# A change to a kernel

A Trainium2 kernel in Tile for eight cores. Each change is traced through the code before it is run; then its result is given, and at the end why.

## The inputs

From the reference program:

~~~python
D_MODEL = 2048
BATCH = 1
SEQ = 256
DEPTH = 1
EPS = 1e-6
N_BRANCH = 3
BRANCH_WIDTH = D_MODEL // 4
SGU_GROUPS = 8
SGU_GROUP_DIM = BRANCH_WIDTH // SGU_GROUPS
SGU_CHUNK = 128
MOBA_HEADS = 8
MOBA_HEAD_DIM = BRANCH_WIDTH // MOBA_HEADS
MOBA_BLOCK = 256
MOBA_TOPK = 3
MOBA_QBLOCK = 64
POOL_WINDOWS = (2, 4, 8, 16)
POOL_GROUPS = 4
POOL_GROUP_DIM = BRANCH_WIDTH // POOL_GROUPS
IN_SPLIT_POINTS = tuple(BRANCH_WIDTH * i for i in range(1, 7))
IN_WIDTH = 6 * BRANCH_WIDTH + N_BRANCH * D_MODEL
D_FF = 11 * D_MODEL // 4
CONV_WIDTH = 3
N_MOD = 6
kernel_name = "hybrid_sgu_moba_pool_block"
_first_inputs = setup_float32
_narrow_inputs = setup_float32
~~~

The reference program's inputs, by name, type and shape, before any split over the cores:

~~~text
x: bfloat16 [1, 256, 2048]
c: bfloat16 [1, 2048]
g_pre_mix: bfloat16 [1, 2048]
g_post_mix: bfloat16 [1, 2048]
g_pre_ffn: bfloat16 [1, 2048]
g_post_ffn: bfloat16 [1, 2048]
w_ada: bfloat16 [1, 2048, 12288]
b_ada: bfloat16 [1, 12288]
w_in: bfloat16 [1, 2048, 9216]
b_in: bfloat16 [1, 9216]
sgu_norm_g: bfloat16 [1, 512]
sgu_w: bfloat16 [1, 8, 128, 128]
sgu_b: bfloat16 [1, 8, 128]
pool_w: bfloat16 [1, 4, 128, 128]
pool_scale: bfloat16 [1, 512]
w_sgu_out: bfloat16 [1, 512, 2048]
w_moba_out: bfloat16 [1, 512, 2048]
w_pool_out: bfloat16 [1, 512, 2048]
w_out: bfloat16 [1, 2048, 2048]
w_up: bfloat16 [1, 2048, 11264]
w_conv: bfloat16 [1, 3, 11264]
b_conv: bfloat16 [1, 11264]
w_down: bfloat16 [1, 5632, 2048]
~~~

## The kernel

This version passes the check below. Parts that the changes do not touch are left out, as marked.

~~~python
import ml_dtypes
import numpy as np
import concourse.bass as bass
from concourse import mybir
F32 = mybir.dt.float32
BF = mybir.dt.bfloat16
ACT = mybir.ActivationFunctionType
ALU = mybir.AluOpType
AX = mybir.AxisListType
EPS = 1e-6
ALL = ("core_a", "core_b", "hbm")
GROUPS = [list(range(8))]
def input_shard_spec():
    return {
        "w_sgu_out": (None, None, ALL),
        "w_moba_out": (None, None, ALL),
        "w_pool_out": (None, None, ALL),
        "w_out": (None, ALL, None),
        "w_down": (None, ALL, None),
        "sgu_w": (None, ALL, None, None),
        "sgu_b": (None, ALL, None),
        "sgu_norm_g": (None, ALL),
    }
def _const_tables():
# ... lines 25 to 42 left out
    bf = ml_dtypes.bfloat16
    return ident.astype(bf), np.concatenate([keep, dist], axis=1).astype(bf), core.reshape(1024, 385).astype(bf)
def kernel(tc, ins, outs):
    nc = tc.nc
    V, S, G, T = nc.vector, nc.scalar, nc.gpsimd, nc.tensor
# ... lines 48 to 50 left out
    core_t = nc.inline_tensor(core_np, name="own_core_tbl")
    x = ins["x"][0]
    w_ada, w_in, w_up, w_down = ins["w_ada"][0], ins["w_in"][0], ins["w_up"][0], ins["w_down"][0]
    b_in, b_ada = ins["b_in"][0], ins["b_ada"][0]
    with (
        tc.sbuf_pool(name="sb", bufs=1) as sb,
        tc.sbuf_pool(name="wk", bufs=2) as wk,
        tc.sbuf_pool(name="wr", bufs=6) as wr,
        tc.sbuf_pool(name="wf", bufs=6) as wf,
        tc.sbuf_pool(name="wc", bufs=6) as wc,
        tc.psum_pool(name="ps", bufs=8) as pp,
    ):
        def bank(shape, dt=F32, name="bank"):
            return pp.tile(shape, dt, name=name, tag="bank")
        chain = []
        def load(out, in_, window=1150000):
            d = nc.sync.dma_start(out=out, in_=in_)
            size = 2 * int(np.prod(out.shape))
            i, total = len(chain), size
            while i and total + chain[i - 1][1] <= window:
                i -= 1
                total += chain[i][1]
            if i:
                tc.add_manual_dep(
                    d.ins, chain[i - 1][0].ins.name,
                    mybir.DependencyInfo(mybir.DependencyClass.Sync, mybir.DependencyReason.DATA),
                    reason="few loads in flight",
                )
            chain.append((d, size))
            return d
        bigA = sb.tile([128, 4096], BF, name="bigA")
        bigB = sb.tile([128, 4096], BF, name="bigB")
        xg = bigA[:].rearrange("p (r f) -> p r f", r=8)
        rs = [bigA[:, 2048 * h : 2048 * h + 2048].rearrange("p (r f) -> p r f", r=8) for h in range(2)]
        y_r = [
            [bigB[:, 512 * (4 * h + b) : 512 * (4 * h + b) + 512].rearrange("p (i f) -> p i f", i=4) for b in range(3)]
# ... lines 87 to 90 left out
        modg1 = sb.tile([128, 8, 4], F32, name="modg1")
        modg2a = sb.tile([128, 8, 2], F32, name="modg2a")
        modg2b = sb.tile([128, 8, 4], F32, name="modg2b")
        modg3 = sb.tile([128, 8, 2], F32, name="modg3")
        st_r = [sb.tile([128, 8, 6], F32, name=f"st_r{h}") for h in range(2)]
        pr_r = [sb.tile([128, 8, 64], BF, name=f"pr_r{h}") for h in range(2)]
        outs_sh = [bigA, bigB, modg1, modg2a, modg2b, modg3, *st_r, *pr_r]
        wa1 = [wr.tile([128, 8, 256], BF, name=f"wa1_{i}", tag="ring") for i in range(4)]
        wb = [sb.tile([128, 8, 384], BF, name=f"wb{i}", tag=f"wb{i}") for i in range(2)]
        wgt = [[sb.tile([128, 8, 256], BF, name=f"wgt{b}{kk}", tag=f"big{2 * b + kk}") for kk in range(2)] for b in range(3)]
        wbr = [sb.tile([128, 4, 256], BF, name=f"wbr{b}") for b in range(2)]
        wpo = sb.tile([128, 4, 256], BF, name="wpo")
        wou = sb.tile([128, 2, 2048], BF, name="wou", tag="wou")
        hT = sb.tile([128, 16, 256], BF, name="hT", tag="hT")
        xo = sb.tile([128, 512], BF, name="xo")
        xres = [sb.tile([128, 256], BF, name=f"xres{h}") for h in range(2)]
        idt = sb.tile([128, 128], BF, name="idt")
        msk = sb.tile([128, 384], BF, name="msk")
        cort = sb.tile([128, 385], BF, name="cort")
        rows1 = sb.tile([128, 128], BF, name="rows1")
        rows2 = sb.tile([8, 704], BF, name="rows2")
        rows3 = sb.tile([9, 256], BF, name="rows3")
        sgw = sb.tile([128, 128], BF, name="sgw")
        plw = sb.tile([128, 4, 128], BF, name="plw")
        brow = sb.tile([1, 384], BF, name="brow")
        gbc = sb.tile([128, 64], BF, name="gbc")
        gp8 = sb.tile([8, 2, 256], BF, name="gp8")
# ... lines 118 to 120 left out
        with tc.collective(replica_groups=GROUPS, shared_outs=[t[:] for t in outs_sh], sems=24) as cc, tc.manual_schedule():
            sem_i = [0]
            def send(pieces, dst, **pat):
                sem = cc.sems[sem_i[0]]
                sem_i[0] += 1
                total = 0
                for o, i in pieces:
                    total += cc.remote_dma_broadcast_einops(o, i, remote_sem=sem, **pat)
                cc.wait_inc(sem, total, acquire=[dst])
            def rows_of(ap):
                return ap.rearrange("(r p) -> r p", p=128)
            V.memset(rows1[:], 0.0)
            mhalf = sb.tile([128, 1], F32, name="mhalf")
            V.memset(mhalf[:], -0.5)
            ones = sb.tile([1, 128], BF, name="ones")
            V.memset(ones[:], 1.0)
            pid_sp = nc.sync.partition_id()
            S.dma_start(out=idt[:], in_=ident_t[:, :])
            S.dma_start(out=rows1[0:16, :], in_=rows_of(ins["c"][0]))
            S.dma_start(out=wpo[:], in_=ins["w_pool_out"][0].rearrange("(g p) n -> p g n", p=128))
            S.dma_start(out=rows1[16:32, :], in_=rows_of(ins["g_pre_mix"][0]))
            S.dma_start(out=wbr[0][:], in_=ins["w_sgu_out"][0].rearrange("(p i) n -> p i n", i=4))
            G.dma_start(out=rows1[32:36, :], in_=rows_of(ins["pool_scale"][0]))
            G.dma_start(out=rows1[36:37, :], in_=ins["sgu_b"][0])
            nc.sync.dma_start(
                out=xo[:], in_=x[bass.ds(pid_sp * 32, 32), :].rearrange("t (q f) -> (t q) f", q=4)
            )
            def load_k(t, w, kk, col, n):
                for j in range(2):
                    r0 = 1024 * kk + 512 * j
                    load(
                        t[:, 4 * j : 4 * j + 4, :],
                        w[r0 : r0 + 512, bass.ds(pid_sp * n + col, n)].rearrange("(k p) n -> p k n", p=128),
                    )
            for kk in range(2):
                for m in range(2):
                    load_k(wa1[2 * kk + m], w_ada, kk, 2048 * m, 256)
            for kk in range(2):
                load_k(wb[kk], w_in, kk, 0, 384)
            for b in range(3):
                for kk in range(2):
                    load_k(wgt[b][kk], w_in, kk, 3072 + 2048 * b, 256)
            load(wbr[1][:], ins["w_moba_out"][0].rearrange("(p i) n -> p i n", i=4))
            for n in range(2):
                for k in range(2):
                    load(
                        wou[:, k, 1024 * n : 1024 * n + 1024],
                        ins["w_out"][0, 128 * k : 128 * k + 128, 1024 * n : 1024 * n + 1024],
                    )
            wa2 = []
            for m in (2, 4, 3):
                for kk in range(2):
                    t = wr.tile([128, 8, 256], BF, name=f"wa2_{m}{kk}", tag="ring")
                    load_k(t, w_ada, kk, 2048 * m, 256)
                    wa2.append(t)
            def load_ffn():
                tags = {"A2": "wb0", "B2": "wb1", "A3": "hT", "B3": "wou"}
                for i in range(4):
                    for half, nm in ((0, "A"), (1, "B")):
                        key = f"{nm}{i}"
                        wu[key] = sb.tile([128, 4, 768 - 64 * half], BF, name="wu" + key, tag=tags.get(key, "wu" + key))
                    for j in range(2):
                        for half, nm in ((0, "A"), (1, "B")):
                            r0 = 512 * i + 256 * j
                            load(
                                wu[f"{nm}{i}"][:, 2 * j : 2 * j + 2, 0:704],
                                w_up[r0 : r0 + 256, bass.ds(pid_sp * 704 + 5632 * half, 704)].rearrange(
                                    "(k p) n -> p k n", p=128
                                ),
                            )
                for i in range(6):
                    wd.append(sb.tile([128, 2048], BF, name=f"wd{i}", tag=f"big{i}"))
                load(wd[5][64:128, :], w_down[640:704, :])
                for i in range(5):
                    for n in range(2):
                        s = slice(1024 * n, 1024 * n + 1024)
                        load(wd[i][:, s], w_down[128 * i : 128 * i + 128, s])
                for kk in range(2):
                    t = wr.tile([128, 8, 256], BF, name=f"wa3_{kk}", tag="ring")
                    load_k(t, w_ada, kk, 2048 * 5, 256)
                    wa3.append(t)
            wu, wd, wa3 = {}, [], []
            pid_g = nc.gpsimd.partition_id()
            G.dma_start(out=rows3[0:6, :], in_=b_ada.rearrange("(m n) -> m n", m=6)[:, bass.ds(pid_g * 256, 256)])
            G.dma_start(
                out=rows3[6:9, :], in_=b_in[3072:9216].rearrange("(m n) -> m n", m=3)[:, bass.ds(pid_g * 256, 256)]
            )
            G.dma_start(out=rows1[40:56, :], in_=rows_of(ins["g_pre_ffn"][0]))
            pid_v = nc.vector.partition_id()
            grp = sb.tile([128, 48], F32, name="grp")
            V.tensor_reduce(grp[:, 0:16], ident.rearrange("p (t q) -> p t q", q=8), AX.X, ALU.add)
            V.tensor_reduce(grp[:, 16:48], ident.rearrange("p (t q) -> p t q", q=4), AX.X, ALU.add)
            blk = sb.tile([128, 16, 8], F32, name="blk")
            blk4 = sb.tile([128, 32, 4], F32, name="blk4")
            V.tensor_scalar(
                blk4[:], grp[:, 16:48].rearrange("p (t o) -> p t o", o=1).broadcast_to([128, 32, 4]), 1.0 / 2048.0, None, ALU.mult
            )
            V.tensor_scalar(
                blk[:], grp[:, 0:16].rearrange("p (t o) -> p t o", o=1).broadcast_to([128, 16, 8]), 1.0 / 2048.0, None, ALU.mult
            )
            perm = sb.tile([128, 128], BF, name="perm")
            V.tensor_copy(perm[:].rearrange("p (t q) -> p t q", q=8), ident.rearrange("p (q t) -> p t q", q=8))
            sel = sb.tile([8, 16, 8], BF, name="sel")
            V.tensor_copy(sel[:], idt[0:8, 0:8].rearrange("p (o q) -> p o q", o=1).broadcast_to([8, 16, 8]))
            def rstd_of(var_ap, name):
                ve = wk.tile([128, 1], F32, name="ve", tag="ve_" + name)
                V.tensor_scalar(ve[:], var_ap, EPS, None, ALU.add)
                r = wk.tile([128, 1], F32, name=name, tag=name)
                G.tensor_tensor(r[:], ve[:], mhalf[:], ALU.pow)
                return r
            def token_rstd(src, name, block, width):
                junk = wk.tile([128, width], BF, name="jk", tag="jk")
                s = wk.tile([128, 1], F32, name="s", tag="s_" + name)
                S.activation(junk[:], src, ACT.Square, accum_out=s[:])
                pm = bank([128, 1])
                T.matmul(pm[:], block, s[:], start=True, stop=True)
                return rstd_of(pm[:], name)
            r = token_rstd(xo[:], "rx", blk4[:].rearrange("p t q -> p (t q)"), 512)
            xn = sb.tile([128, 512], BF, name="xn")
            V.tensor_scalar(xn[:], xo[:], r[:, 0:1], None, ALU.mult)
            px = bank([128, 4, 128], BF)
            for i in range(4):
                T.transpose(px[:, i, :], xn[:, 128 * i : 128 * i + 128], ident)
            xs = sb.tile([128, 512], BF, name="xs")
            V.tensor_copy(
                xs[:].rearrange("p (q i t) -> p q i t", q=4, i=4), px[:].rearrange("p i (t q) -> p q i t", q=4)
            )
            send([(xg, xs[:])], xg, repeat="R p f -> S p R f")
            tp = bank([128, 128], BF)
            T.transpose(tp[:], rows1[:], ident)
            vec = sb.tile([128, 56], F32, name="vec")
            V.tensor_copy(vec[:], tp[:, 0:56])
            gpre, psc, sgb, gpre2 = vec[:, 16:32], vec[:, 32:36], vec[:, 36:37], vec[:, 40:56]
            th = sb.tile([128, 16], F32, name="th")
            S.activation(th[:], vec[:, 0:16], ACT.Tanh, scale=0.5)
            cnd = sb.tile([128, 16], F32, name="cnd")
            V.scalar_tensor_tensor(cnd[:], th[:], 1.0, vec[:, 0:16], ALU.add, ALU.mult)
            cond = sb.tile([128, 16], BF, name="cond")
            V.tensor_scalar(cond[:], cnd[:], 0.5, None, ALU.mult)
            t3 = bank([128, 2, 10], BF)
            for e in range(2):
                T.transpose(t3[:, e, 0:9], rows3[:, 128 * e : 128 * e + 128], idt[0:9, 0:9])
            vec3 = sb.tile([128, 9, 2], F32, name="vec3")
            V.tensor_copy(vec3[:].rearrange("p m e -> p e m"), t3[:, :, 0:9])
            bgh = sb.tile([128, 6], F32, name="bgh")
            V.tensor_scalar(bgh[:], vec3[:, 6:9, :].rearrange("p m e -> p (m e)"), 0.5, None, ALU.mult)
            for g in range(4):
                S.activation(wpo[:, g, :], wpo[:, g, :], ACT.Copy, scale=psc[:, g : g + 1])
            pb = [sb.tile([128, 22, 64], BF, name=f"pb{h}") for h in range(2)]
            G.dma_start(out=brow[:], in_=b_in[bass.ds(pid_g * 384, 384)].rearrange("(o n) -> o n", o=1))
            G.dma_start(out=cort[:], in_=core_t[bass.ds(pid_g * 128, 128), :])
            G.dma_start(out=gbc[:], in_=ins["sgu_norm_g"][0].rearrange("(o n) -> o n", o=1).broadcast_to([128, 64]))
            for h in range(2):
                G.memset(pb[h][:], 0.0)
            def warm_up(n):
                warm = bank([128, 256])
                for _ in range(n):
                    T.matmul(warm[:], ident, xs[:, 0:256], start=True, stop=True)
            warm_up(10)
            def gemv(parts, dst):
                pm = bank([128, 2 * len(parts)])
                last = (1, len(parts) - 1, 1, 7)
                for kk in range(2):
                    for i, (tiles, m) in enumerate(parts):
                        for e in range(2):
                            for k in range(8):
                                T.matmul(
                                    pm[:, 2 * i + e : 2 * i + e + 1],
                                    tiles[kk][:, k, 128 * e : 128 * e + 128],
                                    cond[:, 8 * kk + k : 8 * kk + k + 1],
                                    start=(kk, i, e, k) == (0, 0, 0, 0),
                                    stop=(kk, i, e, k) == last,
                                )
                for i, (tiles, m) in enumerate(parts):
                    V.tensor_tensor(dst[:, 2 * i : 2 * i + 2], pm[:, 2 * i : 2 * i + 2], vec3[:, m, :], ALU.add)
            ml1 = sb.tile([128, 4], F32, name="ml1")
            gemv([((wa1[0], wa1[2]), 0), ((wa1[1], wa1[3]), 1)], ml1)
            send([(modg1[:], ml1[:])], modg1[:], repeat="R p f -> S p R f")
            for n in range(3):
                G.dma_start(
                    out=(msk, sgw, plw)[n][:],
                    in_=(mask_t[:, :], ins["sgu_w"][0, 0], ins["pool_w"][0].rearrange("g (p r) d -> (g p) r d", r=4))[n],
                )
            for n in range(2):
                G.dma_start(out=gp8[:, n, :], in_=ins[("g_post_mix", "g_post_ffn")[n]][0].rearrange("(q f) -> q f", q=8))
            for h in range(2):
                G.dma_start(
                    out=xres[h][:], in_=x[bass.ds(pid_g * 16 + 128 * h, 16), :].rearrange("t (q f) -> (t q) f", q=8)
                )
            G.dma_start(
                out=rows2[0:6, :],
                in_=ins["w_conv"][0].rearrange("v (a n) -> (v a) n", a=2)[:, bass.ds(pid_g * 704, 704)],
            )
            G.dma_start(
                out=rows2[6:8, :], in_=ins["b_conv"][0].rearrange("(a n) -> a n", a=2)[:, bass.ds(pid_g * 704, 704)]
            )
            warm_up(22)
            a1 = sb.tile([128, 8, 2], F32, name="a1")
            V.scalar_tensor_tensor(
# ... lines 320 to 329 left out
            sec = [sb.tile([128, 6, 64], BF, name=f"sec{h}") for h in range(2)]
            qT = sb.tile([64, 256], BF, name="qT")
            kT = sb.tile([64, 256], BF, name="kT")
            gu_g = [sb.tile([128, 64], F32, name=f"gug{h}") for h in range(2)]
            gu_b = [sb.tile([128, 64], F32, name=f"gub{h}") for h in range(2)]
            gvv = [sb.tile([128, 2, 64], F32, name=f"gvv{h}") for h in range(2)]
# ... lines 336 to 349 left out
            def sections(h):
                for s in (1, 0, 2, 3, 5, 4):
                    V.tensor_copy(sec[h][:, s, :], pr_r[h][:, bass.ds((pid_v + 8 * s) // 6, 1), :].rearrange("p o f -> p (o f)"))
                    if s == 1:
                        S.activation(gvv[h][:, 1, :], sec[h][:, 1, :], ACT.Gelu_apprx_tanh)
                    if s == 0:
                        S.activation(gvv[h][:, 0, :], sec[h][:, 0, :], ACT.Gelu_apprx_tanh)
            def sgu_stats(h):
                st = sb.tile([128, 6], F32, name=f"st{h}")
                V.bn_stats(st[:], gvv[h][:, 1, :])
                send([(st_r[h][:], st[:])], st_r[h][:], repeat="R p f -> S p R f")
            def sgu_gates(h):
                V.tensor_tensor(gu_g[h][:], gvv[h][:, 0, :], gbc[:], ALU.mult)
                V.tensor_scalar(gu_b[h][:], gvv[h][:, 0, :], sgb, None, ALU.mult)
            def share_y(h, b, src):
                send([(y_r[h][b], src)], y_r[h][b], repeat="R (p i) f -> S (R p) i f", sizes={"i": 4, "p": 16})
            def qk(h):
                tok = slice(128 * h, 128 * h + 128)
                pq = bank([128, 128], BF)
                T.transpose(pq[:], sec[h][:, 2:4, :].rearrange("p s n -> p (s n)"), ident)
                V.tensor_scalar(qT[:, tok], pq[0:64, :], 0.125, None, ALU.mult)
                V.tensor_copy(kT[:, tok], pq[64:128, :])
            def pool_branch(h):
                po = bank([64, 128])
                if h == 0:
                    T.matmul(po[:], sec[0][:, 5, :], cort[:, 0:128], start=True, stop=True)
                else:
                    T.matmul(po[:], sec[0][:, 5, :], cort[:, 128:256], start=True, stop=False)
                    T.matmul(po[:], sec[1][:, 5, :], cort[:, 256:384], start=False, stop=True)
                yp = sb.tile([64, 128], BF, name=f"yp{h}")
                V.tensor_copy(yp[:], po[:])
                share_y(h, 2, yp[:])
            def moba_scores(h):
                n = 128 * (h + 1)
                sc = bank([128, 256])
                T.matmul(sc[:, 0:n], qT[:, 128 * h : 128 * h + 128], kT[:, 0:n], start=True, stop=True)
                lg = wf.tile([128, 256], F32, name="lg", tag="f1k")
                V.scalar_tensor_tensor(lg[:, 0:n], dist[:, 256 - n : 256], slope[:, 0:1], sc[:, 0:n], ALU.mult, ALU.add)
                mx = wk.tile([128, 1], F32, name="mx", tag="mx")
                V.tensor_reduce(mx[:], lg[:, 0:n], AX.X, ALU.max, negate=True)
                ex = wf.tile([128, 256], F32, name="ex", tag="f1k")
                sm = wk.tile([128, 1], F32, name="sm", tag="sm")
                S.activation(ex[:, 0:n], lg[:, 0:n], ACT.Exp, bias=mx[:, 0:1], accum_out=sm[:])
                return ex, sm
            def moba_probs(h, ex, sm):
                n = 128 * (h + 1)
                ri = wk.tile([128, 1], F32, name="ri", tag="ri")
                V.reciprocal(ri[:], sm[:])
                pr = wk.tile([128, 256], BF, name="pr", tag="pr")
                V.tensor_scalar(pr[:, 0:n], ex[:, 0:n], ri[:, 0:1], None, ALU.mult)
                ptp = bank([128, 2, 128], BF)
                for a in range(h + 1):
                    T.transpose(ptp[:, a, :], pr[:, 128 * a : 128 * a + 128], ident)
                pT = wk.tile([128, 2, 128], BF, name="pT", tag="pT")
                V.tensor_copy(pT[:, 0 : h + 1, :], ptp[:, 0 : h + 1, :])
                return pT
            def moba_values(h, pT):
                ov = bank([64, 128])
                for a in range(h + 1):
                    T.matmul(ov[:], sec[a][:, 4, :], pT[:, a, :], start=a == 0, stop=a == h)
                ym = sb.tile([64, 128], BF, name=f"ym{h}")
                V.tensor_copy(ym[:], ov[:])
                share_y(h, 1, ym[:])
            def sgu_norm(h):
                mv = wk.tile([128, 2], F32, name="mv", tag="mv")
                V.bn_aggr(mv[:], st_r[h][:].rearrange("p r f -> p (r f)"))
                r = rstd_of(mv[:, 1:2], "rv")
                vn = wk.tile([128, 64], BF, name="vn", tag="vn")
                V.tensor_scalar(vn[:], gvv[h][:, 1, :], mv[:, 0:1], r[:, 0:1], ALU.subtract, ALU.mult)
                return vn
            def sgu_mix(h, vn):
                mx = bank([128, 64])
                T.matmul(mx[:], sgT[:], vn[:], start=True, stop=True)
                y1 = wk.tile([128, 64], F32, name="y1", tag="y1")
                V.tensor_tensor(y1[:], mx[:], gu_g[h][:], ALU.mult)
                y2 = wk.tile([128, 64], BF, name="y2", tag="y2")
                V.tensor_tensor(y2[:], y1[:], gu_b[h][:], ALU.add)
                return y2
            def sgu_send(h, y2):
                yt = bank([64, 128], BF)
                T.transpose(yt[:], y2[:], ident)
                ys = sb.tile([64, 128], BF, name=f"ys{h}")
                V.tensor_copy(ys[:], yt[:])
                share_y(h, 0, ys[:])
            gt = [sb.tile([128, 2, 256], BF, name=f"gt{b}") for b in range(3)]
            def gate(b, c, h0=0, nh=2):
                tok = slice(128 * h0, 128 * (h0 + nh))
                pg = bank([128, 128 * nh])
                for k in range(16):
                    T.matmul(
                        pg[:], wgt[b][k // 8][:, k % 8, 128 * c : 128 * c + 128], hT[:, k, tok], start=k == 0, stop=k == 15
                    )
                S.activation(gt[b][:, c, tok], pg[:], ACT.Tanh, bias=bgh[:, 2 * b + c : 2 * b + c + 1], scale=0.5)
            plT = sb.tile([128, 4, 128], BF, name="plT")
            wpp = sb.tile([128, 4, 256], BF, name="wpp")
            sgT = sb.tile([128, 128], BF, name="sgT")
            slope = sb.tile([128, 1], F32, name="slope")
            def sgu_weights():
                tq = bank([128, 128], BF)
                T.transpose(tq[:], sgw[:], ident)
                V.tensor_tensor(sgT[:], tq[:], keep, ALU.mult)
            def pool_transposes():
                tl = bank([128, 4, 128], BF)
                for i in range(4):
                    T.transpose(tl[:, i, :], plw[:, i, :], ident)
                V.tensor_copy(plT[:], tl[:])
            def pool_weights():
                for i2 in range(2):
                    pw = bank([128, 2, 256])
                    for i in range(2):
                        for g in range(4):
                            T.matmul(
                                pw[32 * g : 32 * g + 32, i, :],
                                plT[:, 2 * i2 + i, 32 * g : 32 * g + 32],
                                wpo[:, g, :],
                                start=True,
                                stop=True,
                                tile_position=(0, 32 * g),
                            )
                    S.copy(wpp[:, 2 * i2 : 2 * i2 + 2, :], pw[:])
            def merge(h):
                tok = slice(128 * h, 128 * h + 128)
                parts = []
                for b, w in enumerate((wbr[0], wbr[1], wpp)):
                    pb_ = bank([128, 2, 128])
                    for c in range(2):
                        for i in range(4):
                            T.matmul(
                                pb_[:, c, :], w[:, i, 128 * c : 128 * c + 128], y_r[h][b][:, i, :], start=i == 0, stop=i == 3
                            )
                    t = wf.tile([128, 2, 128], F32, name=f"mg{b}", tag="f1k")
                    V.scalar_tensor_tensor(t[:], gt[b][:, :, tok], 1.0, pb_[:], ALU.add, ALU.mult)
                    parts.append(t)
                V.tensor_tensor(parts[0][:], parts[0][:], parts[1][:], ALU.add)
                mg = wk.tile([128, 2, 128], BF, name="mg", tag="mg")
                V.tensor_tensor(mg[:], parts[0][:], parts[2][:], ALU.add)
                return mg
            def partial_out(h, lhs, rhs, nk, scale, between=()):
                sbp = wk.tile([128, 2048], BF, name="sbp", tag="sbp")
                sem = cc.sems[sem_i[0]]
                sem_i[0] += 1
                total = 0
                for n in range(4):
                    po = bank([128, 512])
                    for k in range(nk):
                        T.matmul(po[:], lhs(k), rhs(k, n), start=k == 0, stop=k == nk - 1)
                    o = sbp[:, 512 * n : 512 * n + 512]
                    if n % 2:
                        V.tensor_scalar(o, po[:], scale, None, ALU.mult)
                    else:
                        S.activation(o, po[:], ACT.Copy, scale=scale)
                    total += cc.remote_dma_broadcast_einops(
                        rs[h][32 * n : 32 * n + 32], o, remote_sem=sem,
                        rearrange="R (S t) (q f) -> S (q t) R f", sizes={"t": 16, "q": 2},
                    )
                    if n < len(between):
                        between[n]()
                cc.wait_inc(sem, total, acquire=[rs[h]])
            def w_out_half(h, mg, between=()):
                partial_out(h, lambda k: mg[:, k, :], lambda k, n: wou[:, k, 512 * n : 512 * n + 512], 2, 0.5, between)
            def spread(src, name):
                mb = wk.tile([128, 2, 16, 8], BF, name="mb", tag="mb")
                pb_ = bank([128, 2, 128])
                for e in range(2):
                    V.tensor_copy(mb[:, e], src[:, :, e].rearrange("p (o r) -> p o r", o=1).broadcast_to([128, 16, 8]))
                    T.matmul(pb_[:, e, :], mb[:, e].rearrange("p t r -> p (t r)"), ident, start=True, stop=True)
                return pb_[:].rearrange("p e d -> p (e d)")
            gpb = [sb.tile([128, 256], F32, name=f"gpb{i}") for i in range(2)]
            gg1, gg2 = gpb
            ml2a = sb.tile([128, 2], F32, name="ml2a")
            ml2b = sb.tile([128, 4], F32, name="ml2b")
            ml3 = sb.tile([128, 2], F32, name="ml3")
            cw = sb.tile([128, 44], F32, name="cw")
            def small_tables():
                for i in range(2):
                    pb_ = bank([128, 256])
                    T.matmul(pb_[:], sel[:].rearrange("p t q -> p (t q)"), gp8[:, i, :], start=True, stop=True)
                    S.copy(gpb[i][:], pb_[:])
                tw = bank([128, 6, 8], BF)
                for i in range(5):
                    T.transpose(tw[:, i, :], rows2[:, 128 * i : 128 * i + 128], idt[0:8, 0:8])
                T.transpose(tw[0:64, 5, :], rows2[:, 640:704], idt[0:8, 0:8])
                cw3 = cw[:].rearrange("p (v i) -> p v i", i=11)
                for a in range(2):
                    V.tensor_copy(cw3[:, :, 6 * a : 6 * a + 5], tw[:, 0:5, a::2].rearrange("p i v -> p v i"))
                    V.tensor_copy(cw3[64 * a : 64 * a + 64, :, 5], tw[0:64, 5, a::2])
            def reduced(r):
                py = bank([128, 256])
                for k in range(8):
                    T.matmul(py[:], perm[:], r[:, k, :], start=k == 0, stop=k == 7)
                return py
            blk_ = blk[:].rearrange("p t q -> p (t q)")
            x2 = [sb.tile([128, 256], F32, name=f"x2_{h}") for h in range(2)]
            def square_sum(src, name):
                junk = wk.tile([128, 256], BF, name="jk", tag="jk")
                s = wk.tile([128, 1], F32, name="s", tag="s_" + name)
                S.activation(junk[:], src, ACT.Square, accum_out=s[:])
                return s
            def token_mean(s, name):
                pm = bank([128, 1])
                T.matmul(pm[:], blk_, s[:], start=True, stop=True)
                return rstd_of(pm[:], name)
            def middle(h):
                py = reduced(rs[h])
                s = square_sum(py[:], "r1")
                yield
                r = token_mean(s, "r1")
                t = wf.tile([128, 256], F32, name="t1", tag="f1k")
                V.scalar_tensor_tensor(t[:], py[:], r[:, 0:1], gg1[:], ALU.mult, ALU.mult)
                V.tensor_tensor(x2[h][:], t[:], xres[h][:], ALU.add)
                s = square_sum(x2[h][:], "r2")
                yield
                r = token_mean(s, "r2")
                hb = wk.tile([128, 256], BF, name="hb", tag="hb")
                V.tensor_scalar(hb[:], x2[h][:], r[:, 0:1], None, ALU.mult)
                yield
                pt = bank([128, 2, 128], BF)
                for e in range(2):
                    T.transpose(pt[:, e, :], hb[:, 128 * e : 128 * e + 128], ident)
                hs = sb.tile([128, 256], BF, name=f"hs{h}")
                V.tensor_copy(
                    hs[:].rearrange("p (e q t) -> p e q t", e=2, q=8), pt[:].rearrange("p e (t q) -> p e q t", q=8)
                )
                send([(h2g[h], hs[:])], h2g[h], repeat="R p f -> S p R f")
                yield
            a2 = sb.tile([128, 8, 2], F32, name="a2")
            h2T = sb.tile([128, 16, 256], BF, name="h2T")
            def modulate(h):
                for k in range(16):
                    q, e = k // 2, k % 2
                    o = h2T[:, k, 128 * h : 128 * h + 128].rearrange("p (r t) -> p r t", r=8)
                    i = h2g[h][:, :, 128 * e + 16 * q : 128 * e + 16 * q + 16]
                    sc, sh = a2[:, q, e : e + 1], modg2b[:, q, 2 + e : 3 + e]
                    if k % 3 == 1:
                        S.activation(o, i, ACT.Identity, bias=sh, scale=sc)
                    else:
                        V.tensor_scalar(o, i, sc, sh, ALU.mult, ALU.add)
            actT = sb.tile([128, 6, 256], BF, name="actT")
            G.memset(actT[0:64, 5, :], 0.0)
            zs = [sb.tile([128, 258], BF, name=f"zs{i}") for i in range(11)]
# ... lines 590 to 593 left out
            slot = {t: i for i, t in enumerate(order)}
            def tails(i):
                for j in range(2):
                    G.tensor_copy(wu[f"A{i}"][:, 2 * j : 2 * j + 2, 704:768], wu[f"B{i}"][:, 2 * j : 2 * j + 2, 640:704])
            def up(h, i, tiles=order, js=(0, 1)):
                wl, wr_ = wu[f"A{i}"], wu[f"B{i}"]
                tok = slice(128 * h, 128 * h + 128)
                for t in tiles:
                    s = slot[t]
                    o = pz[h][s // 4][:, s % 4, :]
                    for kk in [2 * j + d for j in js for d in range(2)]:
                        k = 4 * i + kk
                        w = wl[:, kk, 128 * t : 128 * t + 128] if t < 6 else wr_[:, kk, 128 * t - 768 : 128 * t - 640]
                        T.matmul(
                            o, w, h2T[:, k, tok], start=k == 0 and s % 4 == 0, stop=k == 15 and s in (3, 7, 10)
                        )
            def conv(h, i):
                c0 = 128 * h
                p = pz[h][slot[i] // 4][:, slot[i] % 4, :]
                S.copy(zs[i][:, 2 + c0 : 130 + c0], p)
                acc = wc.tile([128, 128], F32, name="acc", tag="acc")
                S.activation(acc[:], p, ACT.Identity, bias=cw[:, 33 + i : 34 + i], scale=cw[:, 22 + i : 23 + i])
                V.scalar_tensor_tensor(
                    acc[:], zs[i][:, 1 + c0 : 129 + c0], cw[:, 11 + i : 12 + i], acc[:], ALU.mult, ALU.add
                )
                V.scalar_tensor_tensor(acc[:], zs[i][:, c0 : 128 + c0], cw[:, i : i + 1], acc[:], ALU.mult, ALU.add)
                return acc
            def glu(h, i, ga, va):
                tok = slice(128 * h, 128 * h + 128)
                gl = wk.tile([128, 128], F32, name="gl", tag="gl")
                if i == 5:
                    S.activation(gl[64:128, :], ga[0:64, :], ACT.Gelu_apprx_tanh)
                    G.tensor_tensor(actT[64:128, 5, tok], gl[64:128, :], ga[64:128, :], ALU.mult)
                else:
                    S.activation(gl[:], ga[:], ACT.Gelu_apprx_tanh)
                    G.tensor_tensor(actT[:, i, tok], gl[:], va[:], ALU.mult)
            def finish_up(h, chunks):
                acc, ready = {}, []
                for t in order:
                    for c in chunks:
                        up(h, c, (t,))
                    if slot[t] in (3, 7, 10):
                        for u in order[slot[t] // 4 * 4 : slot[t] + 1]:
                            acc[u] = conv(h, u)
                            while ready:
                                glu(h, *ready.pop())
                            if u == 5:
                                ready.append((5, acc[5], None))
                            elif u > 5:
                                ready.append((u - 6, acc[u - 6], acc[u]))
                while ready:
                    glu(h, *ready.pop())
            load_ffn()
            project(0)
            V.tensor_copy(slope[:], cort[:, 384:385])
            project(1)
            gate(0, 0, 0, 1)
            sections(0)
            sgu_stats(0)
            gate(0, 1, 0, 1)
            qk(0)
            pool_branch(0)
# ... lines 656 to 658 left out
            sgu_gates(1)
            gate(1, 0, 0, 1)
            ex0 = moba_scores(0)
            qk(1)
            pool_branch(1)
            sgu_weights()
            gate(1, 1, 0, 1)
            ex1 = moba_scores(1)
            vn0 = sgu_norm(0)
            pT0 = moba_probs(0, *ex0)
            gate(2, 0, 0, 1)
            y20 = sgu_mix(0, vn0)
            vn1 = sgu_norm(1)
            moba_values(0, pT0)
            pool_transposes()
            gate(2, 1, 0, 1)
            sgu_send(0, y20)
            pT1 = moba_probs(1, *ex1)
            y21 = sgu_mix(1, vn1)
            pool_weights()
            moba_values(1, pT1)
            sgu_send(1, y21)
            gate(0, 0, 1, 1)
            mg0 = merge(0)
            gemv([((wa2[0], wa2[1]), 2)], ml2a)
            send([(modg2a[:], ml2a[:])], modg2a[:], repeat="R p f -> S p R f")
            gate(0, 1, 1, 1)
            w_out_half(0, mg0)
            gemv([((wa2[2], wa2[3]), 4), ((wa2[4], wa2[5]), 3)], ml2b)
            send([(modg2b[:], ml2b[:])], modg2b[:], repeat="R p f -> S p R f")
            small_tables()
            gate(1, 0, 1, 1)
            V.tensor_tensor(gg1[:], spread(modg2a, "g1"), gg1[:], ALU.mult)
            gate(1, 1, 1, 1)
            mid0, mid1 = middle(0), middle(1)
            next(mid0)
            gate(2, 0, 1, 1)
            next(mid0)
            gate(2, 1, 1, 1)
            mg1 = merge(1)
            next(mid0)
            w_out_half(1, mg1, (lambda: None, lambda: next(mid0)))
            V.scalar_tensor_tensor(
                a2[:], modg2b[:, :, 0:2], 1.0, gpre2.rearrange("p (r e) -> p r e", e=2), ALU.add, ALU.mult
            )
            G.memset(wd[5][0:64, :].bitcast(F32), 0.0)
            modulate(0)
            tails(0)
            pz.append([bank([128, 4, 128]) for _ in range(3)])
            up(0, 0, js=(0,))
            next(mid1)
            up(0, 0, js=(1,))
            next(mid1)
            tails(1)
            up(0, 1, js=(0,))
            next(mid1)
            up(0, 1, js=(1,))
            next(mid1)
            modulate(1)
            tails(2)
            tails(3)
            up(0, 2)
            pz.append([bank([128, 4, 128]) for _ in range(3)])
            up(1, 0)
            finish_up(0, (3,))
            up(1, 1)
            finish_up(1, (2, 3))
            def down(h, between=()):
                tok = slice(128 * h, 128 * h + 128)
                def lhs(k):
                    return actT[:, k, tok]
                def rhs(k, n):
                    return wd[k][:, 512 * n : 512 * n + 512]
                partial_out(h, lhs, rhs, 6, 1.0, between)
            def finish(h):
                py = reduced(rs[h])
                s = square_sum(py[:], "r3")
                yield
                r = token_mean(s, "r3")
                t = wf.tile([128, 256], F32, name="t3", tag="f1k")
                V.scalar_tensor_tensor(t[:], py[:], r[:, 0:1], gg2[:], ALU.mult, ALU.mult)
                ob = wk.tile([128, 256], BF, name="ob", tag="ob")
                V.tensor_tensor(ob[:], t[:], x2[h][:], ALU.add)
                yield
                send([(og[h], ob[:])], og[h], repeat="R p f -> S p R f")
                nc.sync.dma_start(
                    out=outs[0][0, 128 * h : 128 * h + 128, :].rearrange("(r t) (q f) -> (t q) r f", t=16, q=8), in_=og[h]
                )
                yield
            def mod3():
                gemv([((wa3[0], wa3[1]), 5)], ml3)
                send([(modg3[:], ml3[:])], modg3[:], repeat="R p f -> S p R f")
            down(0, (lambda: None, mod3))
            V.tensor_tensor(gg2[:], spread(modg3, "g2"), gg2[:], ALU.mult)
            fin0, fin1 = finish(0), finish(1)
            down(1, (lambda: None, lambda: next(fin0), lambda: next(fin0)))
            next(fin0)
            warm_up(8)
            for _ in range(3):
                next(fin1)
~~~

## The check

Each version is built for the chip and then run in the instruction-level simulator with its race detector on. The run must end, and the outputs must be finite and agree with the reference within bounds. A version can fail by a data race, a semaphore race, a deadlock, NaN or inf, wrong values, a read of memory that it has not written, or a refusal by the build. The simulator fills memory that was never written with NaN and refuses most reads of bytes that still belong to an earlier tile. Tile gives a tile its slot at its first write; tiles of one tag take their slots in the order in which the code first writes them, while other ready work may be reordered; a deadlock over slots is found when the kernel is built. The race detector takes semaphore waits and drains, with what follows from them, as order. Queue order serves between TensorE's matmuls and transposes, except in the row-tile case below; on another engine it does not order a compute instruction's write after an earlier compute instruction's read, whatever the distance. It also counts as data races, when nothing orders them, two engines on one PSUM bank and 32-partition quadrant, reads included; two matmuls from different row tiles of one tiling mode into one bank and quadrant; and two Pool instructions in which different Q7 cores both read or both write the same 16 partitions, the cores being counted from each operand's start partition. A wait on an engine's compute instruction covers its earlier compute instructions. Most reads of SBUF or PSUM bytes last written under another tensor's name are refused, padding included.

## Change 1, to the kernel above

~~~diff
--- before.py
+++ after.py
@@ -62,7 +62,7 @@
     ):
         def bank(shape, dt=F32, name="bank"):
             return pp.tile(shape, dt, name=name, tag="bank")
-        chain = []
+        chain, hold = [], []
         def load(out, in_, window=1150000):
             d = nc.sync.dma_start(out=out, in_=in_)
             size = 2 * int(np.prod(out.shape))
@@ -75,6 +75,12 @@
                     d.ins, chain[i - 1][0].ins.name,
                     mybir.DependencyInfo(mybir.DependencyClass.Sync, mybir.DependencyReason.DATA),
                     reason="few loads in flight",
+                )
+            if hold:
+                tc.add_manual_dep(
+                    d.ins, hold.pop().ins.name,
+                    mybir.DependencyInfo(mybir.DependencyClass.Sync, mybir.DependencyReason.DATA),
+                    reason="exchange goes first",
                 )
             chain.append((d, size))
             return d
@@ -155,24 +161,6 @@
             for kk in range(2):
                 for m in range(2):
                     load_k(wa1[2 * kk + m], w_ada, kk, 2048 * m, 256)
-            for kk in range(2):
-                load_k(wb[kk], w_in, kk, 0, 384)
-            for b in range(3):
-                for kk in range(2):
-                    load_k(wgt[b][kk], w_in, kk, 3072 + 2048 * b, 256)
-            load(wbr[1][:], ins["w_moba_out"][0].rearrange("(p i) n -> p i n", i=4))
-            for n in range(2):
-                for k in range(2):
-                    load(
-                        wou[:, k, 1024 * n : 1024 * n + 1024],
-                        ins["w_out"][0, 128 * k : 128 * k + 128, 1024 * n : 1024 * n + 1024],
-                    )
-            wa2 = []
-            for m in (2, 4, 3):
-                for kk in range(2):
-                    t = wr.tile([128, 8, 256], BF, name=f"wa2_{m}{kk}", tag="ring")
-                    load_k(t, w_ada, kk, 2048 * m, 256)
-                    wa2.append(t)
             def load_ffn():
                 tags = {"A2": "wb0", "B2": "wb1", "A3": "hT", "B3": "wou"}
                 for i in range(4):
@@ -199,7 +187,26 @@
                     t = wr.tile([128, 8, 256], BF, name=f"wa3_{kk}", tag="ring")
                     load_k(t, w_ada, kk, 2048 * 5, 256)
                     wa3.append(t)
-            wu, wd, wa3 = {}, [], []
+            def load_mixer(after):
+                hold.append(after)
+                for kk in range(2):
+                    load_k(wb[kk], w_in, kk, 0, 384)
+                for b in range(3):
+                    for kk in range(2):
+                        load_k(wgt[b][kk], w_in, kk, 3072 + 2048 * b, 256)
+                load(wbr[1][:], ins["w_moba_out"][0].rearrange("(p i) n -> p i n", i=4))
+                for n in range(2):
+                    for k in range(2):
+                        load(
+                            wou[:, k, 1024 * n : 1024 * n + 1024],
+                            ins["w_out"][0, 128 * k : 128 * k + 128, 1024 * n : 1024 * n + 1024],
+                        )
+                for m in (2, 4, 3):
+                    for kk in range(2):
+                        t = wr.tile([128, 8, 256], BF, name=f"wa2_{m}{kk}", tag="ring")
+                        load_k(t, w_ada, kk, 2048 * m, 256)
+                        wa2.append(t)
+            wu, wd, wa2, wa3 = {}, [], [], []
             pid_g = nc.gpsimd.partition_id()
             G.dma_start(out=rows3[0:6, :], in_=b_ada.rearrange("(m n) -> m n", m=6)[:, bass.ds(pid_g * 256, 256)])
             G.dma_start(
@@ -245,6 +252,8 @@
             V.tensor_copy(
                 xs[:].rearrange("p (q i t) -> p q i t", q=4, i=4), px[:].rearrange("p i (t q) -> p q i t", q=4)
             )
+            behind = sb.tile([1, 1], BF, name="behind")
+            G.tensor_copy(behind[:], wa1[2][0:1, 7, 0:1])
             send([(xg, xs[:])], xg, repeat="R p f -> S p R f")
             tp = bank([128, 128], BF)
             T.transpose(tp[:], rows1[:], ident)
@@ -292,9 +301,10 @@
                                     stop=(kk, i, e, k) == last,
                                 )
                 for i, (tiles, m) in enumerate(parts):
-                    V.tensor_tensor(dst[:, 2 * i : 2 * i + 2], pm[:, 2 * i : 2 * i + 2], vec3[:, m, :], ALU.add)
+                    d = V.tensor_tensor(dst[:, 2 * i : 2 * i + 2], pm[:, 2 * i : 2 * i + 2], vec3[:, m, :], ALU.add)
+                return d
             ml1 = sb.tile([128, 4], F32, name="ml1")
-            gemv([((wa1[0], wa1[2]), 0), ((wa1[1], wa1[3]), 1)], ml1)
+            load_mixer(gemv([((wa1[0], wa1[2]), 0), ((wa1[1], wa1[3]), 1)], ml1))
             send([(modg1[:], ml1[:])], modg1[:], repeat="R p f -> S p R f")
             for n in range(3):
                 G.dma_start(
@@ -467,9 +477,8 @@
                                 tile_position=(0, 32 * g),
                             )
                     S.copy(wpp[:, 2 * i2 : 2 * i2 + 2, :], pw[:])
-            def merge(h):
-                tok = slice(128 * h, 128 * h + 128)
-                parts = []
+            def merge_products(h):
+                out = []
                 for b, w in enumerate((wbr[0], wbr[1], wpp)):
                     pb_ = bank([128, 2, 128])
                     for c in range(2):
@@ -477,9 +486,17 @@
                             T.matmul(
                                 pb_[:, c, :], w[:, i, 128 * c : 128 * c + 128], y_r[h][b][:, i, :], start=i == 0, stop=i == 3
                             )
+                    out.append(pb_)
+                return out
+            def merge(h, products, between=lambda: None):
+                tok = slice(128 * h, 128 * h + 128)
+                parts = []
+                for b, pb_ in enumerate(products):
                     t = wf.tile([128, 2, 128], F32, name=f"mg{b}", tag="f1k")
                     V.scalar_tensor_tensor(t[:], gt[b][:, :, tok], 1.0, pb_[:], ALU.add, ALU.mult)
                     parts.append(t)
+                    if b == 1:
+                        between()
                 V.tensor_tensor(parts[0][:], parts[0][:], parts[1][:], ALU.add)
                 mg = wk.tile([128, 2, 128], BF, name="mg", tag="mg")
                 V.tensor_tensor(mg[:], parts[0][:], parts[2][:], ALU.add)
@@ -493,15 +510,17 @@
                     po = bank([128, 512])
                     for k in range(nk):
                         T.matmul(po[:], lhs(k), rhs(k, n), start=k == 0, stop=k == nk - 1)
-                    o = sbp[:, 512 * n : 512 * n + 512]
-                    if n % 2:
-                        V.tensor_scalar(o, po[:], scale, None, ALU.mult)
-                    else:
-                        S.activation(o, po[:], ACT.Copy, scale=scale)
-                    total += cc.remote_dma_broadcast_einops(
-                        rs[h][32 * n : 32 * n + 32], o, remote_sem=sem,
-                        rearrange="R (S t) (q f) -> S (q t) R f", sizes={"t": 16, "q": 2},
-                    )
+                    for j, q, nq in ((n % 2, 0, 2),) if n < 3 else ((0, 0, 1), (1, 1, 1)):
+                        c0 = 512 * n + 256 * q
+                        o, i = sbp[:, c0 : c0 + 256 * nq], po[:, 256 * q : 256 * (q + nq)]
+                        if j:
+                            V.tensor_scalar(o, i, scale, None, ALU.mult)
+                        else:
+                            S.activation(o, i, ACT.Copy, scale=scale)
+                        total += cc.remote_dma_broadcast_einops(
+                            rs[h][32 * n + 16 * q : 32 * n + 16 * (q + nq)], o, remote_sem=sem,
+                            rearrange="R (S t) (q f) -> S (q t) R f", sizes={"t": 16, "q": nq},
+                        )
                     if n < len(between):
                         between[n]()
                 cc.wait_inc(sem, total, acquire=[rs[h]])
@@ -560,6 +579,7 @@
                 s = square_sum(x2[h][:], "r2")
                 yield
                 r = token_mean(s, "r2")
+                yield
                 hb = wk.tile([128, 256], BF, name="hb", tag="hb")
                 V.tensor_scalar(hb[:], x2[h][:], r[:, 0:1], None, ALU.mult)
                 yield
@@ -661,67 +681,74 @@
             ex0 = moba_scores(0)
             qk(1)
             pool_branch(1)
+            vn0 = sgu_norm(0)
             sgu_weights()
             gate(1, 1, 0, 1)
             ex1 = moba_scores(1)
-            vn0 = sgu_norm(0)
+            gate(2, 0, 0, 1)
+            gate(2, 1, 0, 1)
+            y20 = sgu_mix(0, vn0)
             pT0 = moba_probs(0, *ex0)
-            gate(2, 0, 0, 1)
-            y20 = sgu_mix(0, vn0)
             vn1 = sgu_norm(1)
+            gate(0, 0, 1, 1)
+            sgu_send(0, y20)
             moba_values(0, pT0)
-            pool_transposes()
-            gate(2, 1, 0, 1)
-            sgu_send(0, y20)
             pT1 = moba_probs(1, *ex1)
             y21 = sgu_mix(1, vn1)
-            pool_weights()
+            pool_transposes()
+            gate(0, 1, 1, 1)
             moba_values(1, pT1)
             sgu_send(1, y21)
-            gate(0, 0, 1, 1)
-            mg0 = merge(0)
+            pool_weights()
+            prod0 = merge_products(0)
             gemv([((wa2[0], wa2[1]), 2)], ml2a)
             send([(modg2a[:], ml2a[:])], modg2a[:], repeat="R p f -> S p R f")
-            gate(0, 1, 1, 1)
+            mg0 = merge(0, prod0)
+            gate(1, 0, 1, 1)
             w_out_half(0, mg0)
             gemv([((wa2[2], wa2[3]), 4), ((wa2[4], wa2[5]), 3)], ml2b)
             send([(modg2b[:], ml2b[:])], modg2b[:], repeat="R p f -> S p R f")
             small_tables()
-            gate(1, 0, 1, 1)
+            gate(1, 1, 1, 1)
             V.tensor_tensor(gg1[:], spread(modg2a, "g1"), gg1[:], ALU.mult)
-            gate(1, 1, 1, 1)
+            gate(2, 0, 1, 1)
             mid0, mid1 = middle(0), middle(1)
             next(mid0)
-            gate(2, 0, 1, 1)
+            gate(2, 1, 1, 1)
             next(mid0)
-            gate(2, 1, 1, 1)
-            mg1 = merge(1)
+            prod1 = merge_products(1)
             next(mid0)
-            w_out_half(1, mg1, (lambda: None, lambda: next(mid0)))
+            mg1 = merge(1, prod1, lambda: next(mid0))
+            w_out_half(1, mg1, (lambda: next(mid0),))
             V.scalar_tensor_tensor(
                 a2[:], modg2b[:, :, 0:2], 1.0, gpre2.rearrange("p (r e) -> p r e", e=2), ALU.add, ALU.mult
             )
             G.memset(wd[5][0:64, :].bitcast(F32), 0.0)
             modulate(0)
             tails(0)
+            warm_up(16)
             pz.append([bank([128, 4, 128]) for _ in range(3)])
-            up(0, 0, js=(0,))
+            up(0, 0)
+            tails(1)
             next(mid1)
-            up(0, 0, js=(1,))
-            next(mid1)
-            tails(1)
             up(0, 1, js=(0,))
             next(mid1)
+            tails(2)
             up(0, 1, js=(1,))
+            up(0, 2, js=(0,))
             next(mid1)
+            next(mid1)
+            up(0, 2, js=(1,))
+            next(mid1)
+            tails(3)
             modulate(1)
-            tails(2)
-            tails(3)
-            up(0, 2)
+            finish_up(0, (3,))
             pz.append([bank([128, 4, 128]) for _ in range(3)])
             up(1, 0)
-            finish_up(0, (3,))
+            gemv([((wa3[0], wa3[1]), 5)], ml3)
+            send([(modg3[:], ml3[:])], modg3[:], repeat="R p f -> S p R f")
             up(1, 1)
+            V.tensor_tensor(gg2[:], spread(modg3, "g2"), gg2[:], ALU.mult)
             finish_up(1, (2, 3))
             def down(h, between=()):
                 tok = slice(128 * h, 128 * h + 128)
@@ -735,24 +762,19 @@
                 s = square_sum(py[:], "r3")
                 yield
                 r = token_mean(s, "r3")
+                yield
                 t = wf.tile([128, 256], F32, name="t3", tag="f1k")
                 V.scalar_tensor_tensor(t[:], py[:], r[:, 0:1], gg2[:], ALU.mult, ALU.mult)
                 ob = wk.tile([128, 256], BF, name="ob", tag="ob")
                 V.tensor_tensor(ob[:], t[:], x2[h][:], ALU.add)
-                yield
                 send([(og[h], ob[:])], og[h], repeat="R p f -> S p R f")
                 nc.sync.dma_start(
                     out=outs[0][0, 128 * h : 128 * h + 128, :].rearrange("(r t) (q f) -> (t q) r f", t=16, q=8), in_=og[h]
                 )
                 yield
-            def mod3():
-                gemv([((wa3[0], wa3[1]), 5)], ml3)
-                send([(modg3[:], ml3[:])], modg3[:], repeat="R p f -> S p R f")
-            down(0, (lambda: None, mod3))
-            V.tensor_tensor(gg2[:], spread(modg3, "g2"), gg2[:], ALU.mult)
             fin0, fin1 = finish(0), finish(1)
-            down(1, (lambda: None, lambda: next(fin0), lambda: next(fin0)))
-            next(fin0)
+            down(0)
+            down(1, (lambda: None, lambda: next(fin0), lambda: next(fin0), lambda: next(fin0)))
             warm_up(8)
             for _ in range(3):
                 next(fin1)
~~~

### Trace

**Step 1. The hunks in order.**
- `chain, hold = [], []` and the block in `load`: a Sync edge from one load to the instruction in `hold`, popped once.
- The loads of `wb`, `wgt`, `wbr[1]`, `wou` and `wa2` move into `load_mixer(after)`. Tags are `wb*`, `big*`, `wou`, `ring`.
- `behind`, a [1,1] bf16 SBUF tile, is written by Pool from `wa1[2]` before the `xg` send.
- `gemv` returns its last Vector add, which `load_mixer` takes.
- `merge` splits into `merge_products` (three banks held) and `merge(h, products, between)`.
- `partial_out` splits n=3 into two evacuations and two broadcasts into `rs[h]`.
- `middle` gains a yield. The mixer, middle, up and down calls are reordered.
- `warm_up(16)` is new. The `wa3` gemv, its send and the `gg2` product move ahead of `up(1, 1)`.
- `finish` moves a yield, and `down(1)` gets four callbacks.

**Step 2. The held load.** Does the edge close a cycle? `hold.append(after)` runs, then the first load (`wb[0]`, j=0) pops it. Later loads find `hold` empty. The target add needs `wa1[0..3]`, `cond` and `vec3`. The four `wa1` tiles are loaded earlier on the Sync queue, `cond` comes from `rows1` over the ScalarE and Pool queues, and `vec3` from `rows3` on Pool. None needs a mixer load. `gemv` always enters its last loop, so `d` is bound. No cycle.

**Step 3. Names and load order.** `wu, wd, wa2, wa3 = {}, [], [], []` stands before the call of `load_mixer`. That call is before `project(0)` and before `load_ffn()`, so `wb0`, `wb1`, `wou` and `big*` still get their mixer tile first. The ring has 6 slots. `wa1` takes 4 and `wa2_20`, `wa2_21` take 2. The next four wait for `wa1`, whose readers are the first gemv and the `behind` copy, both earlier in code. `wa3` waits for two earlier `wa2` tiles, whose gemvs stand before it is needed.

**Step 4. `behind`.** Index 2 is 2*kk+m with kk=1, m=0. Element [0,7,0] is in the j=1 half, written by `t[:, 4:8, :]`. The load is printed before the copy. Pool reads and writes SBUF from partition 0, which is legal. If the following exchange sits behind this copy on Pool, it waits on a local weight load only, and that load waits on no peer. Growth is one tiny tile. The full SBUF total is not formed here.

**Step 5. `partial_out` indices.** n=0: loop ((0,0,2),), columns 0:512, partitions 0:32. n=1: j=1, the same shape at 512:1024, partitions 32:64. n=3: (0,0,1) gives c0=1536, `po[:, 0:256]`, partitions 96:112, and (1,1,1) gives c0=1792, `po[:, 256:512]`, partitions 112:128. The old pattern put (q t) at 32n+16q+t, so q=1 belongs at 112+t. With `q: 1` each piece is 16 partitions by R by 256. The data lands as before. `total` adds each return value, so five broadcasts are counted, and the wait is for the full sum on one semaphore.

**Step 6. Is the n=3 bank a conflict?** ScalarE reads half of `po` and VectorE the other half: one bank, all quadrants, two engines. The Trainium skill's page "PSUM — Partial Sum Buffer" says two such reads at once collide even at disjoint columns. Both reads are of one tile, and Tile's bank tracker serialises any same-bank pair of two engines within a tensor. That orders the pair. The `sbp` halves are disjoint.

**Step 7. Generator counts.** `middle` yields 5 times. `mid0`: after `gate(2, 0, 1, 1)`, after `gate(2, 1, 1, 1)`, after `merge_products(1)`, in `merge` at b==1, in `w_out_half` at n=0. That is 5, and the send is in the fifth, before `modulate(0)`. `mid1`: 1, 1, 2, 1 = 5, before `modulate(1)`. `finish` yields 3 times. `fin0` is called at n=1, 2, 3 of `down(1)` and `fin1` three times. No StopIteration, and both output stores are emitted.

**Step 8. PSUM slots.** Each count is of live banks in code order, against 8. `merge_products(0)` holds 3, the gemv makes 4, and the products are then consumed. `merge_products(1)` holds 3, plus `pm` in `next(mid0)`, making 4. After `pz[0]` (3), `mid1` adds at most one or two. `finish_up(0, (3,))` drains `pz[0]` before `up(1, 0)` writes `pz[1]`. Even if all 6 were still live, the gemv and spread would make 8. No slot waits on a later instruction of its own waiter.

**Step 9. Mixer inputs.** All six half-0 gates precede `merge(0, prod0)`. Half 1 has (0,0), (0,1), (1,0), (1,1), (2,0), (2,1) before `merge(1)`. `sgT` is written by `sgu_weights()` before `sgu_mix(0)`, and `plT` before `pool_weights()`, which precedes `merge_products(0)`. `share_y(0, 2)`, `(0, 1)` and `(0, 0)` all precede it too. The two-slot tags hold: `vn0` is read before `vn1` is written, `y20` is sent before `y21` is made, and `pT0` is used before `pT1`. `f1k` needs at most `lg`, `ex` twice, 4 of 6.

**Step 10. Up accumulation.** `start` is set only for k==0 in slots 0, 4 and 8, which come first in their banks. Slots 1..3 at k=0 find the bits clear and overwrite. Chunks run 0, 1 (j0, j1), 2 (j0, j1), 3 for half 0, and 0, 1, 2, 3 for half 1. `tails(1)` precedes chunk 1, `tails(2)` chunk 2, `tails(3)` chunk 3. `order` is left out, but its use is unchanged. `zs` for half 1 reads columns 128 and 129 after half 0's convs.

**Step 11. FFN loads.** `A3` waits for `hT`, last read by `gate(2, 1, 1, 1)`. `B3` waits for `wou`, last read in `w_out_half(1)`. The `wd` tiles wait for `wgt`, and the `wa3` loads come last. All those readers stand before the early `wa3` gemv on TensorE, so the gemv may stall but cannot lock.

**Step 12. Remote reuse across cores.** Could a peer overwrite `rs[0]` while it is still read? A peer's `down(0)` needs `h2g[0]` from every core, sent only after that core's `reduced(rs[0])`. `rs[1]` follows likewise through `h2g[1]`. The aliases of `h2g` and `og` are left out. `h2g[0]` still leaves only after every core's `rs[0]` pieces, hence after their `merge_products(0)`. Moving its send from n=1 to n=0 on the sender removes no cross-core order, since a peer's `merge(1)` was unordered with it before. `modg3` has its own buffer. Semaphore numbers follow code order, identical on all cores, and the number of semaphores taken is unchanged.

**Step 13. `gg2`.** `small_tables()` writes `gpb[1]` long before the product. `ml3` is written by the gemv before its send, and `gg2` is read only in `finish`. `warm_up(16)` reads `ident` and `xs`, both long written.

**Step 14. Weighing.** No place leads to a failure. The riskiest new access is the paired ScalarE and VectorE read of `po` at n=3. It is closed because `i = po[:, 256 * q : 256 * (q + nq)]` stays within one tile, whose engine pairs Tile orders. Residual risk lies in the hidden aliases and the one-sized `q` of the broadcast. The forecast is a pass.

Verdict before the run: it passes the check (chance of passing: 82 in 100).

### Result

The version passed the check.

## Why change 1 passed

A near version read memory that it had not written, or went out of bounds:

~~~text
concourse.bass_interp.WorkerFailure: Worker process crashed during simulation: 1 (exit code 1), 2 (exit code 1), 3 (exit code 1), 4 (exit code 1), 5 (exit code 1), 6 (exit code 1), 7 (exit code 1), 8 (exit code 1)
Worker 1 raised RuntimeError: Attempt to read data for sbuf tensor wuA1_476 (id: 118) accessed memory that's partially uninitialized
(The other workers' errors are in this exception's `raised`, and on stderr.)
~~~

From that version to this one:

~~~diff
--- before.py
+++ after.py
@@ -730,8 +730,8 @@
             pz.append([bank([128, 4, 128]) for _ in range(3)])
             up(0, 0)
+            tails(1)
             next(mid1)
             up(0, 1, js=(0,))
             next(mid1)
-            tails(1)
             tails(2)
             up(0, 1, js=(1,))
~~~

The place most easily broken is the padding of the `A` weight tiles. `wu["A1"]` is 768 columns wide, but its loads fill only `0:704`. Columns `704:768` come solely from `tails(1)`, which copies `wu["B1"]` columns `640:704`. For tile t=5, `up` reads `wl[:, kk, 128 * t : 128 * t + 128]`, which is columns 640:768, so it takes in those 64 tail columns.

In the near version `tails(1)` stood after `up(0, 1, js=(0,))`. That call reads kk 0 and 1 of `wu["A1"]`, and the copy then counted as a later write. Nothing had filled the tail, and all eight workers crashed. Worker 1's message names `wuA1` as "partially uninitialized". The tile has a tag of its own, so no earlier tile's bytes lay there. The reading matmul is likely the t=5 one; the message names only the tensor.

Here `tails(1)` follows `up(0, 0)` and precedes `up(0, 1, js=(0,))`, as it also did, one `next(mid1)` later, in the kernel before the change. `tails(2)` precedes `up(0, 2, js=(0,))`, and `tails(3)` precedes `finish_up(0, (3,))`. The deciding rule comes from the check and the message: each byte that a matmul reads must have been written first, in the order of the code. The shapes come from the code.

On a chip. No chip run of this version is shown, and a pass in the simulator leaves that open.

The trace in hindsight. The forecast was right. Step 10 decided it: "`tails(1)` precedes chunk 1, `tails(2)` chunk 2, `tails(3)` chunk 3". It did not work out that t=5 reads 640:768 while the loads stop at 704, and step 14 named the `po` reads as the riskiest access instead. Step 13 is false in "`gg2` is read only in `finish`": the product `V.tensor_tensor(gg2[:], spread(modg3, "g2"), gg2[:], ALU.mult)` reads it too, after `small_tables()` wrote it, so nothing breaks. Step 1 is false in placing the `gg2` product ahead of `up(1, 1)`: only the `wa3` gemv and its send stand there, and the product comes between `up(1, 1)` and `finish_up(1, (2, 3))`, still before `finish` reads `gg2`, so the forecast is untouched. The other counts hold when recomputed: five yields of `middle`, three of `finish`, five broadcasts, at most 8 banks. Step 12 rested partly on the left-out aliases of `h2g` and `og`, and step 10 on the left-out `order`. The pass settles those doubts for the simulator only.

To carry over. When calls that fill a tile's padding are moved among calls that read the tile, compare the loaded width with the widest slice read, and check for each tile that the filling call comes before its first reader, even where the reader takes only part of the chunk.
